# A change to a kernel

A Trainium2 kernel in raw Bass. Each change is traced through the code before it is run; then its result is given, and at the end why.

## The inputs

From the reference program:

~~~python
D_MODEL = 1024
BATCH = 1
SEQ = 512
DEPTH = 2
CHUNK = 64
N_MIXERS = 4
Q_BLOCK = 128
EPS = 1e-6
NEG_INF = -1e30
CONV_WIDTH = 3
MLA_HEADS = 16
MLA_Q_LORA = 256
MLA_KV_LORA = 256
MLA_NOPE = 64
MLA_ROPE = 32
MLA_V = 64
ROPE_THETA = 10000.0
GMLP_BLOCK = 128
GMLP_HALF = 2 * D_MODEL
GMLP_GROUPS = 8
GMLP_GC = GMLP_HALF // GMLP_GROUPS
SWA_WINDOW = 128
WIN_CHUNKS = SWA_WINDOW // CHUNK
WIN_KEYS = WIN_CHUNKS * CHUNK
SWA_Q_HEADS = 16
SWA_KV_HEADS = 4
SWA_GROUP = SWA_Q_HEADS // SWA_KV_HEADS
SWA_HD = 64
REL_BUCKETS = 32
REL_MAX_DIST = 128
FFN_HIDDEN = ((8 * D_MODEL + 3 * 256 - 1) // (3 * 256)) * 256
kernel_name = "hybrid_chunk_causal_interleaved_trunk"
_drawn_inputs = setup_inputs
def setup_inputs(seed: int = 0) -> dict:
    key = jax.random.key(seed)
    ks = iter(jax.random.split(key, 40))
    f32 = jnp.float32
    def w(shape, fan_in):
        return jax.random.normal(next(ks), shape, f32) * fan_in ** -0.5
    def gain(shape):
        return 1.0 + 0.05 * jax.random.normal(next(ks), shape, f32)
    na, nb, ncm, nd = (n_layers_of(m) for m in range(N_MIXERS))
    d = D_MODEL
    return {
        "x": jax.random.normal(next(ks), (BATCH, SEQ, d), f32),
        "norm_mix_g": gain((DEPTH, d)),
        "norm_ffn_g": gain((DEPTH, d)),
        "ffn_w_gate": w((DEPTH, d, FFN_HIDDEN), d),
        "ffn_w_up": w((DEPTH, d, FFN_HIDDEN), d),
        "ffn_w_down": w((DEPTH, FFN_HIDDEN, d), FFN_HIDDEN),
        "final_norm_g": gain((d,)),
        "rel_bias": 0.5 * jax.random.normal(next(ks), (REL_BUCKETS, SWA_Q_HEADS), f32),
        "conv_w_in": w((na, d, 3 * d), d),
        "conv_w": w((na, CONV_WIDTH, d), CONV_WIDTH),
        "conv_w_out": w((na, d, d), d),
        "mla_w_dq": w((nb, d, MLA_Q_LORA), d),
        "mla_q_norm_g": gain((nb, MLA_Q_LORA)),
        "mla_w_uq": w((nb, MLA_Q_LORA, MLA_HEADS * (MLA_NOPE + MLA_ROPE)), MLA_Q_LORA),
        "mla_w_dkv": w((nb, d, MLA_KV_LORA + MLA_ROPE), d),
        "mla_kv_norm_g": gain((nb, MLA_KV_LORA)),
        "mla_w_ukv": w((nb, MLA_KV_LORA, MLA_HEADS * (MLA_NOPE + MLA_V)), MLA_KV_LORA),
        "mla_w_o": w((nb, MLA_HEADS * MLA_V, d), MLA_HEADS * MLA_V),
        "gmlp_w_in": w((ncm, d, 2 * GMLP_HALF), d),
        "gmlp_ln_g": gain((ncm, GMLP_HALF)),
        "gmlp_ln_b": 0.02 * jax.random.normal(next(ks), (ncm, GMLP_HALF), f32),
        "gmlp_w_s": w((ncm, GMLP_GROUPS, GMLP_BLOCK, GMLP_BLOCK), GMLP_BLOCK),
        "gmlp_b_s": gain((ncm, GMLP_GROUPS, GMLP_BLOCK)),
        "gmlp_w_out": w((ncm, GMLP_HALF, d), GMLP_HALF),
        "swa_w_qkv": w((nd, d, (SWA_Q_HEADS + 2 * SWA_KV_HEADS) * SWA_HD), d),
        "swa_sinks": jax.random.normal(next(ks), (nd, SWA_Q_HEADS), f32),
        "swa_w_o": w((nd, SWA_Q_HEADS * SWA_HD, d), SWA_Q_HEADS * SWA_HD),
    }
def setup_inputs(seed=0):
    import zlib
    import numpy as np
    out = dict(_drawn_inputs(seed))
    spreads = {}
    factors = {'mla_q_norm_g': 8.0, 'mla_kv_norm_g': 8.0}
    for name, (base, spread) in spreads.items():
        noise = np.random.default_rng([zlib.crc32(name.encode()), seed]).standard_normal(out[name].shape)
        drawn = base * np.exp(spread * noise) if base else spread * noise
        out[name] = __import__('jax').numpy.asarray(drawn.astype(out[name].dtype))
    for name, factor in factors.items():
        out[name] = (out[name] * factor).astype(out[name].dtype)
    return out
~~~

## The kernel

This version passes the check below. Parts that the changes do not touch are left out, as marked.

~~~python
from contextlib import ExitStack
import concourse.bass as bass
from concourse import mybir
F32 = mybir.dt.float32
F32R = mybir.dt.float32r
ACT = mybir.ActivationFunctionType
ALU = mybir.AluOpType
ds = bass.ds
P = 128
EPS = 1e-6
X_BANK, X_BANKS = 3, 4
STAT_BANK = 7
# ... lines 13 to 44 left out
    after, trigger = {}, -1
# ... lines 46 to 48 left out
    plan.update(slots=slots, prev_unit=prev_unit, nth=nth, prev_tile=prev_tile, after=after,
                units=len(slots), tiles=len(banks))
    return plan
def trunk_kernel(nc, w, consts, out):
    x_dram = w["x"].rearrange("b s d -> (b s) d")
    out_dram = out.rearrange("b s d -> (b s) d")
    S, D = x_dram.shape
# ... lines 56 to 58 left out
    TB = S // P
# ... lines 60 to 81 left out
    with ExitStack() as ctx:
# ... lines 83 to 105 left out
        sq, SQ, _ = place("sq", [P, S], F32)
# ... lines 107 to 114 left out
        small, _, _ = place("small", [P, 64], F32)
# ... lines 116 to 121 left out
        N = S // 2
# ... lines 123 to 148 left out
        x_nat, _, _ = place("x_nat", [P, TB, D], F32, HID)
# ... lines 150 to 157 left out
        v_nat, _, e = place("v_nat", [P, TB, HEADS * VD], F32, FREE_HI)
# ... lines 159 to 175 left out
        UNITS = [(0, 2), (2, 2), (4, 2), (6, 2), (8, 2), (10, 1)]
        GROUPS_K = [(0, 4), (4, 4), (8, 3)]
        GROUP_UNITS = (2, 4, 6)
        assert sum(n for _, n in UNITS) == KP == sum(n for _, n in GROUPS_K)
        x_in_hid, _, e = place("x_in_hid", [P, 2, 2, 4, N], F32R, HID)
# ... lines 181 to 183 left out
        o_nat, _, e = place("o_nat", [P, TB, D], F32, XG)
        x_sum, _, e = place("x_sum", [P, KP, N], F32, e)
        gain_row, _, e = place("gain_row", [P, D], F32, e)
# ... lines 187 to 189 left out
        sq_back = chain_rest
        x_front, _, e2 = place("x_front", [P, 2, 3, N], F32R, SIDE + KP * S * 4)
        assert e2 <= XG
        gained, _, e = place("gained", [P, S], F32, e)
        assert e <= TMP_END
        low, sums, rec = (small[:, 8 * n:8 * n + 8].rearrange("p (b j) -> p b j", b=2) for n in range(3))
# ... lines 196 to 201 stand in the diff
        ident_in, tables_in, mix_in, gain_in = sem("ident_in"), sem("tables_in"), sem("mix_in"), sem("gain_in")
        x_in = [sem(f"x_in{c}") for c in range(4)]
        raw_in = [sem(f"raw_in{s}") for s in range(4)]
        w_hi, w_lo, w_used = sem("w_hi"), sem("w_lo"), sem("w_used")
        front_hi, front_lo = sem("front_hi"), sem("front_lo")
        mean_set, z_pad, gain_turned, gain_ready = sem("mean_set"), sem("z_pad"), sem("gain_turned"), sem("gain_ready")
# ... lines 208 to 222 left out
        h_turned, h_copied, tile_done = sem("h_turned"), sem("h_copied"), sem("tile_done")
        added, squared, part_done, gained_done = sem("added"), sem("squared"), sem("part_done"), sem("gained_done")
        root_of, inv_of = sem("root_of"), sem("inv_of")
# ... lines 226 to 240 left out
        q_rope_in = [sem(f"q_rope_in{pair}") for pair in range(PAIRS)]
        s_prod, s_read, exp_done = sem("s_prod"), sem("s_read"), sem("exp_done")
        rec_done, p_ready, p_turned = sem("rec_done"), sem("p_ready"), sem("p_turned")
        pt_front, pt_back, pv_done = sem("pt_front"), sem("pt_back"), sem("pv_done")
        o_hi, o_lo = sem("o_hi"), sem("o_lo")
# ... lines 246 to 251 stand in the diff
                return
            eng.wait_ge(semaphore, value)
        def wait_apart(eng, semaphore, value):
            wait(eng, semaphore, value)
            if not isinstance(value, int):
# ... lines 257 to 265 left out
        EVERY = (0, 1)
        def last_square(i):
            if i == 0:
                return sq_sum[:, :]
            return gained[:, :] if i == DC - 1 else sq_back[:, (i - 1) % 4 if i < 4 else i - 4, :]
        BACK, BACK_BANK = [4, 5, 6, 7, 0, 1, 2, 3], [2, 3, 4, 5, 6, 7, 2, 3]
        PRODUCTS = [
            ("A11", "chain", 0, True, (0, 1), 0, inv_col),
            ("sum", "chain", 4, True, (2, 3), 1, inv_col),
            ("sum", "chain", 0, False, (0, 1), 1, minus_inv),
            ("sum", "side", 4, False, (0, 1), 1, inv_col),
            ("sum", "side", 0, False, (2, 3), 1, minus_inv),
            ("A12", "own", 6, True, (0, 1), 0, inv_col),
            ("A22", "chain", 0, False, (2, 3), 0, inv_col),
        ]
        LAST_P = OPS - 1
        UNIT_ORDER = list(range(42))
        UNIT_NO = {n: i + 1 for i, n in enumerate(UNIT_ORDER)}
        def hid_block(name, g):
            k0, n = GROUPS_K[g]
            odd, half = {"A11": (0, 0), "A12": (1, 0), "A21": (0, 1), "A22": (1, 1)}[name]
            return hid[:, 2 * k0 + odd:2 * (k0 + n):2, half * N:(half + 1) * N]
        def sum_block(g):
            k0, n = GROUPS_K[g]
            return x_sum[:, k0:k0 + n, :]
        def x_source(pos, g):
            return sum_block(g) if PRODUCTS[pos][0] == "sum" else hid_block(PRODUCTS[pos][0], g)
        def x_slot(g):
            return x_front if g == 2 else x_in_hid[:, g]
        def down_rows(l, u, odd, half):
            k0, n = UNITS[u]
            return downs[l][:, 2 * k0 + odd:2 * (k0 + n):2, half * S:(half + 1) * S]
        W_NS, USED_NS, SUM_NS, X_NS = 42, 41, 12, 21
        def w_buffer(buffer, u):
            k0, n = UNITS[u]
            if buffer == "side":
                return side[:, k0:k0 + n, :]
            if buffer == "own":
                return hid[:, 2 * k0:2 * (k0 + n):2, :]
            if u < 4:
                return raw[:, u, :].rearrange("p (k m) -> p k m", m=S)
            return chain_rest[:, k0 - 8:k0 - 8 + n, :]
        def w_slot(n, part):
            pos, u = divmod(n, 6)
            k0, count = UNITS[u]
            if pos == LAST_P and u >= 3:
                return w_in_side[:, part, k0 - 6:k0 - 6 + count, :]
            return wgt[:, part, n % 4, 0:count * S].rearrange("p (k m) -> p k m", m=S)
        def down_w_hi(eng, l, n):
            pos, u = divmod(n, 6)
            buffer = PRODUCTS[pos][1]
            turn = sum(1 for q in range(pos + 1) if PRODUCTS[q][1] == buffer)
# ... lines 318 to 323 left out
            if pos == LAST_P and u >= 3:
# ... lines 325 to 327 left out
            nc.scalar.activation(w_slot(n, 0), w_buffer(buffer, u), ACT.Copy).then_inc(dw_hi, 1)
        def down_w_lo(eng, l, n):
            pos, u = divmod(n, 6)
            eng.wait_ge(dw_hi, W_NS * l + UNIT_NO[n])
            nc.vector.tensor_tensor(w_slot(n, 1), w_buffer(PRODUCTS[pos][1], u), w_slot(n, 0).bitcast(F32),
                                    ALU.subtract).then_inc(dw_lo, 1)
        def down_x_sum(eng, l, pos, g):
            if PRODUCTS[pos][0] != "sum":
# ... lines 336 to 416 left out
        def unit_lo(eng, name, i, u):
# ... lines 418 to 420 left out
            if width == QK:
                nc.vector.tensor_tensor(w_rope[:, :, :], w_rope[:, :, :], gain[:, rows["mix1"]:rows["mix1"] + DC].unsqueeze(2)
                                        .broadcast_to([P, DC, 2 * ROPE]), ALU.mult).then_inc(w_lo, 1)
# ... lines 424 to 448 left out
        def chunk_products(name, i, u, ks, ready, ready0, bank=None):
# ... lines 450 to 458 left out
            acc = ps[:, shape[name][4][u] if bank is None else bank, :]
# ... lines 460 to 484 left out
        def mean_rows(part):
            nc.tensor.matmul(ps[:, STAT_BANK, :], mean[:, :], part, start=True, stop=True).then_inc(stat_done, 1)
# ... lines 487 to 494 left out
        def norm_rows(eng, n):
# ... lines 496 to 500 left out
            nc.scalar.activation(inv[:, :], ps[:, STAT_BANK, :], ACT.Ln, bias=small[:, 48:49]).then_inc(log_done, 1)
            eng.wait_ge(log_done, n + 1)
            nc.scalar.activation(inv[:, :], inv[:, :], ACT.Exp, scale=-0.5).then_inc(inv_ready, 1)
# ... lines 504 to 508 left out
        PAIRS_F = FC // 2
# ... lines 510 to 536 left out
        def make_op_hi(eng, l, i, par, part):
            if part in (0, 3):
                wait(eng, pair_in[par], i * 16 + 16 * (PAIRS_F * l + 1))
            else:
                wait(eng, sum_done, i * 4 + (4 * PAIRS_F * l + 2 * par + 2))
                wait(eng, sum_ve, i * 4 + (4 * PAIRS_F * l + 2 * par + part))
# ... lines 543 to 633 left out
        def _(pool):
# ... lines 635 to 652 left out
            def weight_sums(l, i, par):
                b = blocks(par)
                done = i * 4 + (4 * PAIRS_F * l + 2 * par)
# ... lines 656 to 709 left out
        def _(sc):
# ... lines 711 to 717 left out
            def x_hi_of(m):
                sc.wait_ge(x_turned, m + 1)
                nc.scalar.activation(xg_hi[:, m, :], ps[:, X_BANK + m % X_BANKS, :], ACT.Copy,
                                     scale=gain[:, rows["mix0"] + m:rows["mix0"] + m + 1]).then_inc(x_hi, 1)
# ... lines 722 to 769 left out
            def out_body(name, i):
                l = int(name == "mla_out")
                for u in range(4):
# ... lines 773 to 778 left out
                    nc.scalar.activation(stage[:, at:at + 2, :], xT[:, m, :].rearrange("p (a s) -> p a s", a=2), ACT.Copy,
                                         scale=gain[:, rows[f"ffn{l}"] + m:rows[f"ffn{l}"] + m + 1]).then_inc(xg_new, 1)
                    if m > 1:
                        wait(sc, sq_added, squares_before(2 * l + 1) + m)
                    nc.scalar.activation((sq if m else sq_sum)[:, :], xT[:, m, :],
                                         ACT.Square).then_inc(sq_new if m else sq_added, 1)
# ... lines 785 to 796 left out
            def ffn(l, n_root):
                def copy_u2(g, op0, bank):
                    wait(sc, op_used, op0 + 3)
                    wait(sc, w_u3_done, g)
                    nc.scalar.activation(u2, ps[:, bank, 0:N], ACT.Copy).then_inc(u2_done, 1)
                def group(i, par, first=False):
# ... lines 803 to 808 left out
                    nc.scalar.activation(s1[:, :], ps[:, 4 * par, 0:N], ACT.Copy).then_inc(s1_done, 1)
# ... lines 810 to 814 left out
                    for part in range(1, 4):
                        wait(sc, op_used, op0 + USED_BEFORE[part])
# ... lines 817 to 820 left out
                def down_group():
# ... lines 822 to 825 left out
                    nc.scalar.activation(s1[:, :], ps[:, 4, 0:N], ACT.Copy).then_inc(s1_done, 1)
# ... lines 827 to 851 left out
            def square_half(t, half):
                wait(sc, squared, TB * (1 - half) + t)
                to = (ss_left, ss_right)[half]
                nc.scalar.activation(sq[:, :], o_nat[:, t, half * S:(half + 1) * S], ACT.Square,
                                     accum_out=to[:, t:t + 1]).then_inc(squared, 1)
            def down(l):
# ... lines 858 to 861 left out
                for n in UNIT_ORDER[4:]:
# ... lines 863 to 875 left out
                    if l and n in (32, 35):
                        ts = PRODUCTS[(3, 4)[n == 35]][4]
                        sc.wait_ge(added, 8 * l + (4, 5)[n == 35])
                        for t in ts:
                            square_half(t, 1)
            def back_hi(i):
# ... lines 882 to 884 left out
                nc.scalar.activation(xm_hi[:, m, :], xT[:, m, :], ACT.Copy,
                                     scale=gain[:, rows["mix1"] + m:rows["mix1"] + m + 1]).then_inc(x_hi, 1)
            def back_square(i):
                if 4 <= i < DC - 1:
                    sc.wait_ge(sq_added, squares_before(2) + i - 2)
                nc.scalar.activation(last_square(i), xT[:, BACK[i], :], ACT.Square).then_inc(back_squared if i else sq_added, 1)
# ... lines 891 to 904 left out
            sc.wait_ge(tile_done, 2)
            unit_hi(sc, "latent", 0, 2)
            def square(k, c):
# ... lines 908 to 910 left out
                nc.scalar.activation(lat_square[:, c, :], ps[:, (LC + 1) * k + c, :], ACT.Square).then_inc(lat_sq, 1)
            def latent_rows(k):
# ... lines 913 to 915 left out
                nc.scalar.activation(inv_lat[:, :], inv_lat[:, :], ACT.Exp, scale=-0.5).then_inc(inv_ready, 1)
            def latent_hi(k, g):
                for c in range(LC):
# ... lines 919 to 921 left out
                    nc.scalar.activation(hid_hi[:, LAT + n, :], src, ACT.Copy,
                                         scale=gain[:, rows[g] + c:rows[g] + c + 1]).then_inc(lat_hi, 1)
# ... lines 924 to 955 left out
            def nope_copies(pair):
# ... lines 957 to 960 left out
                for par in range(2):
                    own = slice(64 * par, 64 * par + NOPE)
# ... lines 963 to 970 left out
            def exponentials(hd, n):
                par = hd % 2
                sc.wait_ge(s_read, 3 * hd + n + 2)
                for j in ((3, 1), (2, 0))[n]:
                    blk = prob[:, par, L_OFF[j]:L_OFF[j] + (j + 1) * P]
                    ins = nc.scalar.activation(blk, blk, ACT.Exp, bias=low[:, par, j:j + 1], scale=-1.0,
                                               accum_out=sums[:, par, j:j + 1])
# ... lines 978 to 1010 left out
            def root(t):
                sc.wait_ge(part_done, 1)
                sc.wait_ge(squared, TB + t + 1)
                nc.scalar.activation(root_c[:, t:t + 1], ss_left[:, t:t + 1], ACT.Sqrt, scale=1.0 / D,
                                     bias=part_c[:, t:t + 1]).then_inc(root_of, 1)
            down(1)
            sc.wait_ge(added, 8 + 6)
            for t in (0, 1):
# ... lines 1019 to 1032 stand in the diff
                return t[:, ds(m, 1), :].rearrange("p a s -> p (a s)")
            ve.wait_ge(gain_turned, 1)
            nc.vector.tensor_copy(gain[:, 0:2 * DC], ps[:, STAT_BANK, 0:2 * DC]).then_inc(gain_ready, 1)
            ve.wait_ge(gain_ready, 1)
            for m in range(DC):
                ve.wait_ge(x_hi, m + 1)
                nc.vector.scalar_tensor_tensor(xg_lo[:, m, :], ps[:, X_BANK + m % X_BANKS, :],
                                               gain[:, rows["mix0"] + m:rows["mix0"] + m + 1],
                                               xg_hi[:, m, :].bitcast(F32), ALU.mult, ALU.subtract).then_inc(x_lo, 1)
# ... lines 1042 to 1051 left out
            for n, part in enumerate((x_r, y)):
# ... lines 1053 to 1055 left out
                nc.vector.tensor_tensor(c_r[:, :], c_r[:, :], part[:, :], ALU.add).then_inc(sq_rest, 1)
# ... lines 1057 to 1060 left out
            nc.vector.tensor_tensor(c_r[:, :], c_r[:, :], sq_sum[:, :], ALU.add).then_inc(sq_rest, 1)
# ... lines 1062 to 1069 left out
            def conv_body(i, first=False, bank=0):
# ... lines 1071 to 1073 left out
                nc.vector.tensor_tensor(c_r[:, :], ps[:, bank, :], inv[:, :], ALU.mult).then_inc(tile_free, 1)
                prepare(ve, unit_lo, "conv_in", i, int(first))
                wait(ve, w_used, unit + 2)
                nc.vector.tensor_tensor(x_r[:, :], ps[:, bank + 1, :], inv[:, :], ALU.mult).then_inc(tile_free, 1)
                wait(ve, tile_free, i * 3 + (T0["conv_in"] + 2))
                nc.vector.tensor_tensor(z[:, 2:S + 2], c_r[:, :], x_r[:, :], ALU.mult).then_inc(conv_step, 1)
                wait(ve, conv_step, step + 1)
                nc.vector.tensor_scalar(cv[:, :], z[:, 2:S + 2], gain[:, ds(i + rows["tap2"], 1)], None,
                                        ALU.mult).then_inc(conv_step, 1)
                wait(ve, conv_step, step + 2)
                nc.vector.scalar_tensor_tensor(x_r[:, :], z[:, 1:S + 1], gain[:, ds(i + rows["tap1"], 1)], cv[:, :],
                                               ALU.mult, ALU.add).then_inc(conv_step, 1)
                wait(ve, conv_step, step + 3)
                nc.vector.scalar_tensor_tensor(cv[:, :], z[:, 0:S], gain[:, ds(i + rows["tap0"], 1)], x_r[:, :],
                                               ALU.mult, ALU.add).then_inc(conv_step, 1)
                prepare(ve, unit_lo, "conv_in", i, 1 + int(first))
                wait(ve, w_used, unit + 3)
                nc.vector.tensor_tensor(c_r[:, :], ps[:, bank + 2, :], inv[:, :], ALU.mult).then_inc(tile_free, 1)
                wait(ve, tile_free, i * 3 + (T0["conv_in"] + 3))
                wait(ve, conv_step, step + 4)
                nc.vector.tensor_tensor(y[:, :], c_r[:, :], cv[:, :], ALU.mult).then_inc(y_new, 1)
# ... lines 1095 to 1104 left out
            def first_sums(l):
                b = blocks(1)
                done = 4 * PAIRS_F * l + 2
                ve.wait_ge(pair_in[1], 16 * (PAIRS_F * l + 1))
                ve.wait_ge(op_lo, op_no(l, 0, 1, 0) - OPS + 4)
                ve.wait_ge(sum_done, done)
                nc.vector.tensor_tensor(wide(w_sum, 0), b["A21"], b["A22"], ALU.add).then_inc(sum_done, 1)
                third_sum(l, 0, 1)
                ve.wait_ge(sum_done, done + 1)
# ... lines 1114 to 1123 left out
            def residual(m, bank, used):
                wait(ve, w_used, used)
                nc.vector.tensor_tensor(chunk(xT, m), ps[:, bank, :], chunk(xT, m), ALU.add).then_inc(tile_free, 1)
# ... lines 1127 to 1130 left out
            def out_body(name, i):
                l = int(name == "mla_out")
                for u in range(4):
# ... lines 1134 to 1141 left out
                    def add_square():
                        if m:
# ... lines 1144 to 1146 left out
                            nc.vector.tensor_tensor(sq_sum[:, :], sq_sum[:, :], sq[:, :], ALU.add).then_inc(sq_added, 1)
# ... lines 1148 to 1174 left out
            def ffn(l, n_inv):
                def group(i, par, first=False, last=False):
# ... lines 1177 to 1199 left out
                    if early:
                        nc.vector.tensor_tensor(to[:, 3, 0:P], ps[:, b0 + 1, 0:P], s1[:, 0:P], ALU.add).then_inc(c11_done, 1)
                        nc.vector.tensor_tensor(to[:, 3, P:N], ps[:, b0 + 1, P:N], s1[:, P:N], ALU.add).then_inc(s1_read, 1)
                        nc.vector.tensor_tensor(u2, ps[:, b0 + 1, N:S], s1[:, :], ALU.add).then_inc(u2_done, 1)
                        weights(1)
                    else:
                        nc.vector.tensor_tensor(to[:, 3, :], ps[:, b0 + 1, 0:N], s1[:, :], ALU.add).then_inc(s1_read, 1)
                        weights(1)
                        wait(ve, s1_read, g + 1)
                        nc.vector.tensor_tensor(to[:, 3, :], ps[:, b0 + 1, N:S], to[:, 3, :], ALU.add).then_inc(c11_done, 1)
                    wait(ve, u2_done, g + 1)
                    if not early and not (last and par):
                        nc.vector.tensor_tensor(u2, ps[:, b0, N:S], u2, ALU.add).then_inc(u2_full, 1)
                        wait(ve, u2_full, g - 2 * l)
                    nc.vector.tensor_tensor(w_u3[:, :, :], ps[:, b0 + 2, :].rearrange("p (h n) -> p h n", h=2),
                                            u2.unsqueeze(1).broadcast_to([P, 2, N]), ALU.add).then_inc(w_u3_done, 1)
# ... lines 1216 to 1224 left out
                    nc.vector.tensor_tensor(to[:, 2, :], ps[:, b0 + 3, N:S], w_u3[:, 0, :], ALU.add).then_inc(c12_done, 1)
                    nc.vector.tensor_tensor(to[:, 0:2, :], ps[:, b0 + 2:b0 + 4, 0:N],
                                            w_u3[:, 1, :].unsqueeze(1).broadcast_to([P, 2, N]),
                                            ALU.add).then_inc(set_read, 1)
# ... lines 1229 to 1236 left out
                    if par:
                        wait(ve, act_done, i + (PAIRS_F * l + 1))
                        nc.vector.tensor_tensor(pair, pair, gate, ALU.mult).then_inc(h_new, 1)
                    else:
                        wide_gate = gate.rearrange("p (a h) n -> p a (h n)", a=2)
                        nc.vector.tensor_tensor(wide_gate, wide_gate, inv[:, :].unsqueeze(1).broadcast_to([P, 2, S]),
                                                ALU.mult).then_inc(gate_new, 1)
# ... lines 1244 to 1250 left out
            def add_product(l, pos, tiles=EVERY):
                _, _, bank, _, ts, half, scale = PRODUCTS[pos]
                if pos == 0:
                    if l:
                        ve.wait_ge(h_copied, DC)
                    ve.wait_ge(inv_picked, 2 * l + 2)
                else:
                    ve.wait_ge(added, 8 * l + pos)
                for a in tiles:
                    t = ts[a]
                    if pos == LAST_P:
                        ve.wait_ge(tile_done, 2 * l + a + 1)
                    else:
                        ve.wait_ge(dw_used, USED_NS * l + 6 * (pos + 1))
                    out_half = o_nat[:, t, half * S:(half + 1) * S]
                    if l == 0 and pos in (0, 1, 2, LAST_P):
                        ins = nc.vector.tensor_scalar(out_half, ps[:, bank + a, :], scale[:, t:t + 1], None, ALU.mult)
                    else:
                        ins = nc.vector.scalar_tensor_tensor(out_half, ps[:, bank + a, :], scale[:, t:t + 1], out_half,
                                                             ALU.mult, ALU.add)
                ins.then_inc(added, 1)
            def down(l):
                down_w_lo(ve, l, 2)
                spread = sq_sum[:, :].rearrange("p (t f) -> p t f", t=TB)
                nc.vector.tensor_tensor(spread, inv[:, :].rearrange("p (t f) -> p t f", t=TB),
                                        ident.unsqueeze(1).broadcast_to([P, TB, P]), ALU.mult).then_inc(inv_spread, 1)
# ... lines 1277 to 1281 left out
                nc.vector.tensor_scalar(minus_inv, inv_col, -1.0, None, ALU.mult).then_inc(inv_picked, 1)
# ... lines 1283 to 1299 left out
            def back_add(i):
                m = BACK[i]
                ve.wait_ge(back_turned, i + 1)
                nc.vector.tensor_tensor(xT[:, m, :], ps[:, BACK_BANK[i], :], xT[:, m, :], ALU.add).then_inc(x_back, 1)
            def square_add(i):
                ve.wait_ge(back_squared, i)
                ve.wait_ge(sq_added, squares_before(2) + i)
                nc.vector.tensor_tensor(sq_sum[:, :], sq_sum[:, :], last_square(i), ALU.add).then_inc(sq_added, 1)
            def back_lo(i):
                m = BACK[i]
                ve.wait_ge(x_hi, DC + i + 1)
                nc.vector.scalar_tensor_tensor(xg_lo[:, m, :], xT[:, m, :],
                                               gain[:, rows["mix1"] + m:rows["mix1"] + m + 1],
                                               xm_hi[:, m, :].bitcast(F32), ALU.mult, ALU.subtract).then_inc(x_lo, 1)
# ... lines 1314 to 1335 left out
            def v_copy(n):
                if n % TB == TB - 1:
                    ve.wait_ge(w_used, U0["kv_up"] + 2 * (n // TB) + 2)
# ... lines 1339 to 1342 left out
            def add_squares(k):
                ve.wait_ge(lat_sq, LC * (k + 1))
                nc.vector.tensor_tensor(lat_square[:, 0, :], lat_square[:, 0, :], lat_square[:, 1, :],
                                        ALU.add).then_inc(lat_added, 1)
            def latent_mean(k):
                ve.wait_ge(stat_done, 4 + k)
                nc.vector.scalar_tensor_tensor(lat_mean[:, :], ps[:, STAT_BANK, :], float(D // LORA), lat_eps[:, :], ALU.mult,
                                               ALU.add).then_inc(ms_done, 1)
# ... lines 1351 to 1364 left out
            nc.vector.tensor_scalar(lat_eps[:, :], ps[:, STAT_BANK, :], EPS, EPS, ALU.add, ALU.mult).then_inc(lat_eps_done, 1)
# ... lines 1366 to 1370 left out
            for c in range(LC):
                nc.vector.tensor_tensor(c_kv[:, c, :], ps[:, c, :], inv_lat[:, :], ALU.mult).then_inc(lat_scaled, 1)
# ... lines 1373 to 1392 left out
            nc.vector.tensor_tensor(k_rope[NOPE:P, :], k_rope[NOPE:P, :], rope_s[NOPE:P, :], ALU.add).then_inc(rope_step, 1)
            add_squares(1)
            ve.wait_ge(rope_step, 3)
            nc.vector.tensor_tensor(k_rope[NOPE:P, :], k_rope[NOPE:P, :], inv[NOPE:P, :], ALU.mult).then_inc(k_rope_done, 1)
# ... lines 1397 to 1405 left out
            for c in range(LC):
                nc.vector.tensor_tensor(c_q[:, c, :], c_q[:, c, :], inv_lat[:, :], ALU.mult).then_inc(lat_scaled, 1)
# ... lines 1408 to 1414 left out
            def rotate(g):
# ... lines 1416 to 1423 left out
                acc = ps[:, q_bank(g, 0), :]
                nc.vector.tensor_tensor(q_turned[:, g % 2, 0, :], acc, q_cos[:, :], ALU.mult)
                nc.vector.tensor_tensor(q_turned[:, g % 2, 1, :], acc, q_sin[:, :], ALU.mult).then_inc(q_rot, 1)
            def row_low(hd, ns=(0, 1, 2, 3)):
# ... lines 1428 to 1430 left out
                for n in ns:
# ... lines 1432 to 1435 left out
                    bank, col = {3: (0, 0), 1: (2, 0), 2: (1, 0), 0: (1, 384)}[j]
# ... lines 1437 to 1441 left out
            def factors(hd, ns=(0, 1)):
                par = hd % 2
                for n in ns:
# ... lines 1445 to 1448 left out
                    two = slice(js[1], js[0] + 1, 2)
# ... lines 1450 to 1492 left out
            def finish_early(t):
                ve.wait_ge(root_of, t + 1)
                nc.vector.reciprocal(inv_c[:, t:t + 1], root_c[:, t:t + 1]).then_inc(inv_of, 1)
                ve.wait_ge(inv_of, t + 1)
                nc.vector.scalar_tensor_tensor(o_nat[:, t, :], o_nat[:, t, :], inv_c[:, t:t + 1], gain_row[:, :],
                                               ALU.mult, ALU.mult).then_inc(out_final[0], 1)
            add_product(1, 5)
            ve.wait_ge(squared, TB)
            nc.vector.tensor_scalar(part_c, ss_right, 1.0 / D, EPS, ALU.mult, ALU.add).then_inc(part_done, 1)
            for t in (2, 3):
# ... lines 1503 to 1518 stand in the diff
                if m % 2 == 0:
                    pe.wait_ge(x_in[m // 2], 16)
                if m >= X_BANKS:
                    pe.wait_ge(x_copied, m - X_BANKS + 1)
                for t in range(TB):
# ... lines 1524 to 1549 left out
            def front(u, k):
                return ps[:, shape["conv_in"][4][u], :], slice(k * P, k * P + P)
            def hi_of_x(u, k):
                acc, col = front(u, k)
                nc.tensor.matmul(acc, wgt_hi[:, u, col], xg_hi[:, k, :], start=k == 0, stop=False)
            def lo_of_weights(u, k):
                acc, col = front(u, k)
                nc.tensor.matmul(acc, wgt_lo[:, u, col], xg_hi[:, k, :], start=False, stop=False)
            def lo_of_x(u, k):
                acc, col = front(u, k)
                nc.tensor.matmul(acc, wgt_hi[:, u, col], xg_lo[:, k, :], start=False, stop=False)
# ... lines 1561 to 1606 left out
            def seven_product(l, i, par, p, ks, first=False, last=False):
                bank, half = ((0, 0), (2, 0), (1, 1) if first else (0, 0), (2, 1), (1, 0), (3, 1), (3, 0))[p]
# ... lines 1609 to 1615 left out
                acc = ps[:, 4 * par + bank, half * N:half * N + N]
# ... lines 1617 to 1627 left out
                if p == 2 and last:
                    for k in ks:
                        wh = op_w_hi[:, p, k * P:(k + 1) * P]
                        nc.tensor.matmul(acc, wh, x_op_hi[:, k, x, :], start=False, stop=False, skip_group_check=True)
                        nc.tensor.matmul(acc, wh, x_op_lo[:, k, x, :], start=False, stop=False, skip_group_check=True)
                        ins = nc.tensor.matmul(acc, op_w_lo[:, p, k * P:(k + 1) * P], x_op_hi[:, k, x, :], start=False,
                                               stop=k == DC // 2 - 1, skip_group_check=True)
                    ins.then_inc(op_used, 1)
                    return
                if p == 2 and not first:
                    both = ps[:, 4 * par + bank, :].rearrange("p (h n) -> p h n", h=2)
                    for k in ks:
                        nc.tensor.matmul(both, op_w_hi[:, p, k * P:(k + 1) * P], x_op[:, :, k, x, :], start=False, stop=False,
                                         skip_group_check=True)
                    for k in ks:
                        ins = nc.tensor.matmul(acc, op_w_lo[:, p, k * P:(k + 1) * P], x_op_hi[:, k, x, :], start=False,
                                               stop=k == DC // 2 - 1, skip_group_check=True)
                    ins.then_inc(op_used, 1)
                    return
                for k in ks:
                    if first:
                        pe.wait_ge(x_op_done, 12 * l + 3 * k + (1, 1, 2, 2, 3, 3, 3)[p])
                    col = slice(k * P, (k + 1) * P)
                    ins = product(acc, op_w_hi[:, p, col], op_w_lo[:, p, col], x_op_hi[:, k, x, :], x_op_lo[:, k, x, :],
# ... lines 1652 to 1679 left out
                        seven_product(l, PAIRS_F - 1, par, p, quarters, last=par == 1)
                pe.wait_ge(set_read, group_no(l, PAIRS_F - 1, 0) + 1)
            seven_phase(0, 1)
            def turn_h(m):
                if m >= 2:
                    pe.wait_ge(h_copied, m - 1)
# ... lines 1686 to 1699 stand in the diff
            def down_ready(l, pos, u, k):
                if k == UNITS[u][0]:
                    pe.wait_ge(dw_lo, W_NS * l + UNIT_NO[6 * pos + u])
                if k % 4 == 0:
                    pe.wait_ge(dx_lo, X_NS * l + 3 * pos + k // 4 + 1)
            def turn_back(i, tiles):
                m, bank = BACK[i], BACK_BANK[i]
                if i >= 6:
                    pe.wait_ge(x_back, i - 5)
                for t in tiles:
                    ins = nc.tensor.transpose(ps[:, bank, t * P:(t + 1) * P], o_nat[:, t, m * P:(m + 1) * P], ident)
                if tiles[-1] == TB - 1:
                    ins.then_inc(back_turned, 1)
            def down(l):
                for pos in range(LAST_P):
                    if pos == 1:
                        pe.wait_ge(h_new, PAIRS_F * (l + 1))
                    elif pos >= 2:
                        pe.wait_ge(added, 8 * l + pos - 1)
                    for u, (k0, n) in enumerate(UNITS):
                        for k in range(k0, k0 + n):
                            down_ready(l, pos, u, k)
                            for a in EVERY:
                                ins = down_term(pos, u, k, a)
                        ins.then_inc(dw_used, 1)
                        if l and pos == 0 and u < 4:
                            turn_h(2 * u)
# ... lines 1727 to 1733 stand in the diff
                            ins = down_term(LAST_P, u, k, a)
                        if u == 5:
                            ins.then_inc(tile_done, 1)
                        elif a == 1:
# ... lines 1738 to 1743 stand in the diff
                    turn_back(u - 1, EVERY + (2, 3))
                if a == 1 and u == 0:
                    pe.wait_ge(added, LAST_P)
                    for i in range(4, DC):
                        turn_back(i, EVERY)
                if a == 1 and u == 4:
                    pe.wait_ge(added, LAST_P + 1)
# ... lines 1751 to 1762 left out
            def latent_products(u, ks):
                v, slot, _, _ = unit_numbers("latent", 0, u)
                if ks[0] == BACK[0]:
                    pe.wait_ge(w_lo, v + 1)
                    if u < 2:
                        pe.wait_ge(added, LAST_P + 1 + u)
                for k in ks:
                    if u == 0:
                        pe.wait_ge(x_lo, DC + BACK.index(k) + 1)
                    col = slice(k * P, k * P + P)
# ... lines 1773 to 1776 left out
            def rope_tile():
                tile_wait(pe, "latent", 0, LC)
                pe.wait_ge(w_lo, U0["latent"] + LC + 1)
                for k in range(DC):
                    for n in range(2):
                        p0, tok = (NOPE, 0)[n], slice(n * N, (n + 1) * N)
# ... lines 1783 to 1785 left out
            for u in range(2):
                latent_products(u, BACK[:4])
                if u == 0:
                    pe.wait_ge(added, LAST_P + 2)
# ... lines 1790 to 1820 left out
            def logits(hd):
# ... lines 1822 to 1824 left out
                for n, js in enumerate(((3,), (1,), (2, 0))):
                    if hd:
                        pe.wait_ge(s_read, 3 * (hd - 1) + n + 1)
                    for j in js:
                        W = (j + 1) * P
                        bank, col = {3: (0, 0), 1: (2, 0), 2: (1, 0), 0: (1, 384)}[j]
# ... lines 1831 to 1834 left out
            for half in range(2):
                units = [U0["kv_up"] + 2 * half + n for n in range(2)]
                slot = plan["slots"][units[0]]
                for pair in range(4):
# ... lines 1839 to 1849 left out
                    for c in range(LC):
# ... lines 1851 to 1853 left out
                        wh, wl = (part[:, s, col:col + P] for part in (wgt_hi, wgt_lo))
# ... lines 1855 to 1859 left out
                for b in range(TB):
# ... lines 1861 to 1866 left out
                    for c in range(LC):
                        vh, vl = (part[:, slot:slot + 2, 512 + c * 256:768 + c * 256] for part in (wgt_hi, wgt_lo))
                        acc = ps[:, 4 + n_v % 3, :].rearrange("p (s n) -> p s n", s=2)
# ... lines 1870 to 1877 left out
            def turn(hd):
# ... lines 1879 to 1882 left out
                for bs in ((0,), (2,), (1, 3)):
                    for b in bs:
                        bank, col = {0: (3, 0), 2: (5, 0), 1: (4, 0), 3: (4, 384)}[b]
# ... lines 1886 to 1907 left out
            pe.wait_ge(v_out, 2 * TB - 2)
# ... lines 1909 to 1913 left out
            pe.wait_ge(v_out, 2 * TB)
# ... lines 1915 to 1983 left out
~~~

## The check

Each version is built for the chip and then run in the instruction-level simulator with its race detector on. The run must end, and the outputs must be finite and agree with the reference within bounds. A version can fail by a data race, a semaphore race, a deadlock, NaN or inf, wrong values, a read of memory that it has not written, or a refusal by the build. The simulator fills memory that was never written with NaN and refuses most reads of bytes that still belong to an earlier tile.

## Change 1, to the kernel above

~~~diff
--- before.py
+++ after.py
@@ -196,6 +196,7 @@
         inv_col, minus_inv = small[:, 0:TB], small[:, 4:4 + TB]
         ss_right, ss_left, part_c = small[:, 8:8 + TB], small[:, 16:16 + TB], small[:, 24:24 + TB]
         root_c, inv_c = small[:, 32:32 + TB], small[:, 40:40 + TB]
+        ss_front = small[:, 52:53]
         ps = ctx.enter_context(nc.psum_tensor("ps", [P, 8, 512], F32))
         def sem(name):
             return ctx.enter_context(nc.semaphore(name))
@@ -246,6 +247,7 @@
         inv_ready = sem("inv_ready")
         stored = sem("stored")
         out_final = [sem("out_final_ve"), sem("out_final_sc")]
+        front_done, front_added = sem("front_done"), sem("front_added")
         passed = {e.engine: sem(f"passed_{n}") for n, e in (("sp", nc.sync), ("pool", nc.gpsimd), ("dve", nc.vector))}
         def wait(eng, semaphore, value):
             if isinstance(value, int) and value <= 0:
@@ -1019,14 +1021,26 @@
                 square_half(t, 0)
             for t in (0, 1):
                 root(t)
-            for t in (2, 3):
-                sc.wait_ge(added, 8 + 7 + t - 2)
-                square_half(t, 0)
-                root(t)
+            def scale_right(t):
                 sc.wait_ge(inv_of, t + 1)
                 sc.wait_ge(gained_done, t - 1)
                 nc.scalar.activation(o_nat[:, t, S:D], o_nat[:, t, S:D], ACT.Copy,
                                      scale=inv_c[:, t:t + 1]).then_inc(out_final[1], 1)
+            sc.wait_ge(added, 8 + 7)
+            square_half(2, 0)
+            root(2)
+            scale_right(2)
+            sc.wait_ge(front_added, 1)
+            sc.wait_ge(squared, TB + 3)
+            nc.scalar.activation(sq[:, 0:N], o_nat[:, 3, 0:N], ACT.Square, accum_out=ss_front).then_inc(squared, 1)
+            sc.wait_ge(added, 8 + 8)
+            sc.wait_ge(squared, TB + 4)
+            nc.scalar.activation(sq[:, N:S], o_nat[:, 3, N:S], ACT.Square, accum_out=ss_left[:, 3:4]).then_inc(squared, 1)
+            sc.wait_ge(part_done, 2)
+            sc.wait_ge(squared, TB + 5)
+            nc.scalar.activation(root_c[:, 3:4], ss_left[:, 3:4], ACT.Sqrt, scale=1.0 / D,
+                                 bias=part_c[:, 3:4]).then_inc(root_of, 1)
+            scale_right(3)
         @block.vector
         def _(ve):
             def chunk(t, m):
@@ -1503,16 +1517,36 @@
                 nc.vector.tensor_tensor(o_nat[:, t, S:D], o_nat[:, t, S:D], gain_row[:, S:D], ALU.mult).then_inc(gained_done, 1)
             for t in (0, 1):
                 finish_early(t)
-            for t in (2, 3):
-                add_product(1, LAST_P, (t - 2,))
-                ve.wait_ge(added, 8 + 7 + t - 2)
-                nc.vector.tensor_tensor(gained[:, :], o_nat[:, t, 0:S], gain_row[:, 0:S], ALU.mult).then_inc(gained_done, 1)
+            front, rest = slice(0, N), slice(N, S)
+            scale, bank = PRODUCTS[LAST_P][6], PRODUCTS[LAST_P][2]
+            def finish_late(t):
                 ve.wait_ge(root_of, t + 1)
                 nc.vector.reciprocal(inv_c[:, t:t + 1], root_c[:, t:t + 1]).then_inc(inv_of, 1)
                 ve.wait_ge(inv_of, t + 1)
                 ve.wait_ge(gained_done, t + 1)
                 nc.vector.tensor_scalar(o_nat[:, t, 0:S], gained[:, :], inv_c[:, t:t + 1], None,
                                         ALU.mult).then_inc(out_final[0], 1)
+            def add_last(cols):
+                return nc.vector.scalar_tensor_tensor(o_nat[:, 3, cols], ps[:, bank + 1, cols], scale[:, 3:4],
+                                                      o_nat[:, 3, cols], ALU.mult, ALU.add)
+            add_product(1, LAST_P, (0,))
+            ve.wait_ge(added, 8 + 7)
+            nc.vector.tensor_tensor(gained[:, :], o_nat[:, 2, 0:S], gain_row[:, 0:S], ALU.mult).then_inc(gained_done, 1)
+            ve.wait_ge(front_done, 1)
+            add_last(front).then_inc(front_added, 1)
+            finish_late(2)
+            ve.wait_ge(front_added, 1)
+            ve.wait_ge(out_final[0], 3)
+            nc.vector.tensor_tensor(gained[:, front], o_nat[:, 3, front], gain_row[:, front], ALU.mult).then_inc(front_added, 1)
+            ve.wait_ge(tile_done, 4)
+            add_last(rest).then_inc(added, 1)
+            ve.wait_ge(squared, TB + 4)
+            nc.vector.scalar_tensor_tensor(part_c[:, 3:4], ss_front, 1.0 / D, part_c[:, 3:4], ALU.mult,
+                                           ALU.add).then_inc(part_done, 1)
+            ve.wait_ge(added, 8 + 8)
+            nc.vector.tensor_tensor(gained[:, rest], o_nat[:, 3, rest], gain_row[:, rest], ALU.mult).then_inc(gained_done, 1)
+            ve.wait_ge(front_added, 2)
+            finish_late(3)
         @block.tensor
         def _(pe):
             def turn_x(m):
@@ -1686,14 +1720,14 @@
                 for t in range(TB):
                     ins = nc.tensor.transpose(ps[:, 2 + m % 2, t * P:(t + 1) * P], xT[:, m, t * P:(t + 1) * P], ident)
                 ins.then_inc(h_turned, 1)
-            def down_term(pos, u, k, a):
+            def down_term(pos, u, k, a, cols=slice(0, S)):
                 n = 6 * pos + u
                 _, _, bank, new, _, _, _ = PRODUCTS[pos]
                 g = min(k // 4, 2)
                 tok, at = slice(a * P, (a + 1) * P), k - GROUPS_K[g][0]
                 xh, xl = (x_slot(g)[:, part, at, tok] for part in range(2))
-                wh, wl = (w_slot(n, part)[:, k - UNITS[u][0], :] for part in range(2))
-                acc = ps[:, bank + a, :]
+                wh, wl = (w_slot(n, part)[:, k - UNITS[u][0], cols] for part in range(2))
+                acc = ps[:, bank + a, cols]
                 nc.tensor.matmul(acc, xh, wh, start=new and k == 0, stop=False, skip_group_check=not new)
                 nc.tensor.matmul(acc, xh, wl, start=False, stop=False, skip_group_check=not new)
                 return nc.tensor.matmul(acc, xl, wh, start=False, stop=k == KP - 1, skip_group_check=not new)
@@ -1727,7 +1761,8 @@
                             turn_h(2 * u + 1)
                 pe.wait_ge(added, 8 * l + LAST_P - 1)
                 for a in EVERY:
-                    for u, (k0, n) in enumerate(UNITS):
+                    split = 4 if l and a == 1 else len(UNITS)
+                    for u, (k0, n) in enumerate(UNITS[:split]):
                         for k in range(k0, k0 + n):
                             if a == 0:
                                 down_ready(l, LAST_P, u, k)
@@ -1738,6 +1773,12 @@
                             ins.then_inc(dw_used, 1)
                         if l == 0:
                             after_last(a, u)
+                if l:
+                    for half, done in enumerate((front_done, tile_done)):
+                        for u in (4, 5):
+                            for k in range(UNITS[u][0], UNITS[u][0] + UNITS[u][1]):
+                                ins = down_term(LAST_P, u, k, 1, slice(half * N, half * N + N))
+                        ins.then_inc(done, 1)
             def after_last(a, u):
                 if a == 0 and u in (2, 4):
                     turn_back(u - 2, EVERY + (2, 3))
~~~

### Trace

1. The diff, hunk by hunk.
- Hunk 1 adds `ss_front = small[:, 52:53]`.
- Hunk 2 adds semaphores `front_done` and `front_added`.
- Hunk 3 (scalar) keeps tile 2 whole. It cuts tile 3's left square into `[0:N]` (sum in `ss_front`) and `[N:S]` (sum in `ss_left[:, 3:4]`), then waits on `part_done` 2 before the root.
- Hunk 4 (vector) replaces the loop over tiles 2 and 3. Tile 3 is added in two column halves from `ps[:, bank + 1, cols]`.
- Hunk 5 gives `down_term` a `cols` argument for weights and accumulator.
- Hunk 6 stops the unit loop at 4 units for l=1, a=1.
- Hunk 7 runs units 4 and 5 twice, first for columns 0:256 (`front_done`), then for 256:512 (`tile_done`).

2. Shapes. S=512 and N=256. The last product is `("A22", "chain", 0, False, (2, 3), 0, inv_col)`, so bank=0, new=False, tiles (2, 3), half 0. Tile 3 accumulates in bank 1. `ss_front` is one column, and 52 lies outside the printed views 0:48 and 48:49. Other uses of `small` could sit in lines left out, so this is not settled beyond that.

3. Are the products complete? For l=1, a=1, units 0..3 cover k 0..7 at full width. Units (8,2) and (10,1) then give k=8,9,10 for half 0, and again for half 1. Each k issues three matmuls, so each half gets nine. `start=new and k == 0` is False throughout, so no has_written bits are cleared and both halves add to the earlier sum. `cols` slices `wh`, `wl` and `acc` alike. The arithmetic holds, and every column gets all eleven k.

4. Counts of `tile_done`. l=0 gives 2. l=1, a=0, u=5 gives 3, and the second half gives 4. `add_product(1, LAST_P, (0,))` waits for 2*1+0+1=3, and the rest waits for 4. Both are met. The `dw_used` increment after a=1, u=4 disappears for l=1, so the total falls one short of 82. Do any waits need it? The printed vector wait, 41+6*(pos+1) for pos up to 5, reaches at most 77. The last product's units from 3 on use `w_in_side`. Waits in lines 318 to 327 and 863 to 875 are left out, so nothing printed hangs.

5. Scalar counts. `squared` is TB+2=6 after tiles 0 and 1 and 7 after `square_half(2, 0)`. The front half waits 7 and makes 8; the rest waits 8 and makes 9. The root waits 9. On vector, `part_c` is updated after `squared` 8, when `ss_front` is complete, and raises `part_done` to 2. The root then has bias = part + front/D and scale 1/D on the rest: the full mean. Only the scalar engine raises `squared` in the printed code, so a wait has one meaning.

6. Vector counts. `added` is 14 after product 5, 15 after tile 2 and 16 after tile 3's rest. `gained_done` is 2 after the right halves, 3 for tile 2 and 4 for tile 3; `finish_late` waits t+1, which is 3 and 4. `gained[:, front]` is overwritten only after `ve.wait_ge(out_final[0], 3)`, where the third increment is tile 2's read of `gained`. `gained[:, rest]` comes later on the same queue and is covered by that wait too. `finish_late(3)` also waits `front_added` 2. The buffer is safe.

7. Could it deadlock? Vector waits on `front_done` before `finish_late(2)`, and the scalar's `scale_right(2)` needs `inv_of` 3 from there. Tensor's last waits before these products are `added` 8+5 and the readiness waits at a=0; none depends on tile 2's finish. The scalar's wait on `front_added` 1 comes after `scale_right(2)`, while vector issues `add_last(front)` before `finish_late(2)`. Vector's `root_of` 3 follows `added` 15. No cycle.

8. SBUF overlap. Scalar squares `o_nat[:, 3, 0:N]` after `front_added` 1, while vector writes columns N:S later, so the bytes are disjoint. Vector writes `o_nat[:, 3, 0:S]` in `finish_late(3)` only after `root_of` 4, behind both squares. The vector operands are legal: one PSUM tensor plus SBUF.

9. Is bank 1 shared at one time? Tensor's side is `for half, done in enumerate((front_done, tile_done))`. After the last matmul of half 0 raises `front_done`, it goes straight on to nine matmuls into `ps[:, 1, 256:512]`, with no wait. Vector's side is `ve.wait_ge(front_done, 1)` and then `add_last(front)`, which reads `ps[:, 1, 0:256]` on all 128 partitions. The columns differ, but 512 fp32 columns make one 2 KiB bank.

10. The Trainium skill's PSUM page says that TensorE writing and VectorE reading one bank × quadrant at once raises `PSUM_COLLISION`, even on disjoint columns, and that the guard must go by bank rather than address. `front_done` orders only the first half before the read. Nothing orders the second half's writes against it: the next tensor/vector order is `tile_done` 4, which holds back only `add_last(rest)`.

11. Does timing keep them apart? Vector has prior work for tile 2, but tile 3's units 0..3 and its front half take far longer: 8*3 full-width matmuls, then nine half-width ones. Vector is therefore likely to be waiting at `front_done`. The nine following matmuls, about 110 ns each warm by N/2.4, run while it reads 256 columns. The overlap is the purpose of the split. In the old code the vector read of bank 1 waited for `tile_done` 4, with nothing more written there.

12. Weighing. Values, counts and SBUF order close on the printed lines. The lost `dw_used` increment is a minor open point. The one fault met is the unordered pair in bank 1: tensor writing columns 256:512 while vector reads 0:256. It should be reported at `add_last(front)`, before any output is compared. The forecast is a PSUM bank conflict.

Verdict before the run: it fails with a data race (chance of passing: 10 in 100).

### Result

The version failed with a data race.

~~~text
PsumBankConflict: PSUM bank conflict (core 0): DVE READ(ps) and the earlier PE WRITE(ps) both use PSUM bank 1, partitions 0-31, and nothing orders them: the earlier instruction is PE instruction #5947 and engine DVE is only synchronized with PE instructions through #5938.
Prior Instruction I-7875 :  PE Matmult out=[dt.float32@ps_set+768:[[4096, 128], [1, 256]]] in=[dt.float32r@w_in_side_111_set+2304:[[5120, 128], [1, 256]], dt.float32r@x_front_117_set+1408:[[1536, 128], [1, 128]]] start_tensor_calc=False stop_tensor_calc=True tile_size=(128, 128) tile_position=(0, 0)  update:S[tile_done]++1
Current Instruction I-3970 : DVE TensorScalarPtr wait:S[front_done]>=1 out=[dt.float32@o_nat_112_set+3072:[[4096, 128], [1, 256]]] in=[dt.float32@ps_set+512:[[4096, 128], [1, 256]], dt.float32@small_64_set+3:[[64, 128], [1, 1]], dt.float32@o_nat_112_set+3072:[[4096, 128], [1, 256]]] op0=AluOpType.mult reverse0=False op1=AluOpType.add reverse1=False apply_transpose=False is_tensor_scalar_addr=False is_scalar_tensor_tensor=True is_tensor_tensor_scan=False negate_second_output=False  update:S[front_added]++1
~~~

## Trying a fix

Steps 9 and 10 found this fault: the DVE read of bank 1 columns 0:256, released by `front_done`, meets PE #5947, the last rest-half matmul, which raises `tile_done`; DVE is synchronized only through PE #5938. The remaining half needs a different bank.

~~~diff
--- before.py
+++ after.py
@@ -282,4 +282,5 @@
         ]
         LAST_P = OPS - 1
+        LATE_BANK = PRODUCTS[1][2]
         UNIT_ORDER = list(range(42))
         UNIT_NO = {n: i + 1 for i, n in enumerate(UNIT_ORDER)}
@@ -1527,6 +1528,6 @@
                 nc.vector.tensor_scalar(o_nat[:, t, 0:S], gained[:, :], inv_c[:, t:t + 1], None,
                                         ALU.mult).then_inc(out_final[0], 1)
-            def add_last(cols):
-                return nc.vector.scalar_tensor_tensor(o_nat[:, 3, cols], ps[:, bank + 1, cols], scale[:, 3:4],
+            def add_last(cols, source):
+                return nc.vector.scalar_tensor_tensor(o_nat[:, 3, cols], ps[:, source, cols], scale[:, 3:4],
                                                       o_nat[:, 3, cols], ALU.mult, ALU.add)
             add_product(1, LAST_P, (0,))
@@ -1534,5 +1535,5 @@
             nc.vector.tensor_tensor(gained[:, :], o_nat[:, 2, 0:S], gain_row[:, 0:S], ALU.mult).then_inc(gained_done, 1)
             ve.wait_ge(front_done, 1)
-            add_last(front).then_inc(front_added, 1)
+            add_last(slice(0, S), bank + 1).then_inc(front_added, 1)
             finish_late(2)
             ve.wait_ge(front_added, 1)
@@ -1540,5 +1541,5 @@
             nc.vector.tensor_tensor(gained[:, front], o_nat[:, 3, front], gain_row[:, front], ALU.mult).then_inc(front_added, 1)
             ve.wait_ge(tile_done, 4)
-            add_last(rest).then_inc(added, 1)
+            add_last(rest, LATE_BANK).then_inc(added, 1)
             ve.wait_ge(squared, TB + 4)
             nc.vector.scalar_tensor_tensor(part_c[:, 3:4], ss_front, 1.0 / D, part_c[:, 3:4], ALU.mult,
@@ -1721,13 +1722,14 @@
                     ins = nc.tensor.transpose(ps[:, 2 + m % 2, t * P:(t + 1) * P], xT[:, m, t * P:(t + 1) * P], ident)
                 ins.then_inc(h_turned, 1)
-            def down_term(pos, u, k, a, cols=slice(0, S)):
+            def down_term(pos, u, k, a, cols=slice(0, S), late=False):
                 n = 6 * pos + u
                 _, _, bank, new, _, _, _ = PRODUCTS[pos]
+                to, new, k_new = (LATE_BANK, True, UNITS[4][0]) if late else (bank + a, new, 0)
                 g = min(k // 4, 2)
                 tok, at = slice(a * P, (a + 1) * P), k - GROUPS_K[g][0]
                 xh, xl = (x_slot(g)[:, part, at, tok] for part in range(2))
                 wh, wl = (w_slot(n, part)[:, k - UNITS[u][0], cols] for part in range(2))
-                acc = ps[:, bank + a, cols]
-                nc.tensor.matmul(acc, xh, wh, start=new and k == 0, stop=False, skip_group_check=not new)
+                acc = ps[:, to, cols]
+                nc.tensor.matmul(acc, xh, wh, start=new and k == k_new, stop=False, skip_group_check=not new)
                 nc.tensor.matmul(acc, xh, wl, start=False, stop=False, skip_group_check=not new)
                 return nc.tensor.matmul(acc, xl, wh, start=False, stop=k == KP - 1, skip_group_check=not new)
@@ -1778,5 +1780,5 @@
                         for u in (4, 5):
                             for k in range(UNITS[u][0], UNITS[u][0] + UNITS[u][1]):
-                                ins = down_term(LAST_P, u, k, 1, slice(half * N, half * N + N))
+                                ins = down_term(LAST_P, u, k, 1, slice(half * N, half * N + N), half == 1)
                         ins.then_inc(done, 1)
             def after_last(a, u):
~~~

Bank 1 gets no write after `front_done`. Bank 4 is free: its last read raised `added` to 12 and tensor waited for 13. The late group starts at k=8; vector adds bank 1 at full width, then bank 4's half after `front_added` 1 and `tile_done` 4. Counts stay. The risks are a left-out user of bank 4 and the bank 1 columns 256:512 read without a stop flag. Both look small. Chance of passing: 85 in 100.

The patched version passed the check.

The passing run confirms the cause, and the patch cures the fault: after `front_done` no matmul writes bank 1, though no chip ran it. The nine late matmuls may still overlap the read. The price is bank 4 and a second vector add over columns 256:512 of tile 3. "The remaining half needs a different bank" is too strong: a tensor wait on `front_added` 1 would also order the pair, at the cost of that overlap. The feared left-out user of bank 4 and the missing stop flag gave no error.

## Why change 1 failed

The Trainium skill's PSUM page gives the rule that decides the case: accesses of two engines are kept apart by bank × quadrant, so disjoint columns do not help. Before the change, vector read the last product's sum in bank 1 only after `tile_done` 4, with no later matmul into it.

A chip would be harmed too where the accesses overlap: the page gives error 1004 and wrong data in the reads. Overlap is likely, as tensor does not pause (not run).

The trace in hindsight. The forecast was right. Steps 9 and 10 decided it: one bank, no wait after `front_done`, and a rule that goes by bank. The counts recomputed hold: `squared` 7, 8, 9; `added` 13 to 16; `tile_done` 3 and 4; `dw_used` 81 against 82, with 77 the highest printed wait. Step 11's timing was an estimate; the checker needed only the missing order. Steps 2 and 4 left doubts on left-out lines, about column 52 of `small` and the missing `dw_used` increment. The failing run did not settle them, but the patched version keeps both as they were and passes the check.

To carry over. When a matmul group is split by columns so that another engine can read the first part early, check whether the later matmuls still write the same PSUM bank in the same quadrants: a semaphore on the first part orders only what came before it.
